# A change to a kernel

A Trainium2 kernel in raw Bass. Each change is traced through the code before it is run; then its result is given, and at the end why.

## The inputs

From the reference program:

~~~python
D_MODEL = 2048
BATCH = 1
SEQ = 256
DEPTH = 1
HEAD_DIM = 128
A_Q_HEADS = 8
A_KV_HEADS = 2
A_GROUP = A_Q_HEADS // A_KV_HEADS
A_HALF_WINDOW = 128
B_PATTERNS = ((128, 1), (512, 4), (2048, 16))
B_GROUPS = 3
B_HEADS_PER_GROUP = 4
B_HEADS = B_GROUPS * B_HEADS_PER_GROUP
B_HALF_SPAN = 64
N_BUCKETS = 32
MAX_DISTANCE = 1024
N_ATTN_HEADS = A_Q_HEADS + B_HEADS
PEER_HEADS = 8
PEER_NKEYS = 128
PEER_EXPERTS = PEER_NKEYS * PEER_NKEYS
PEER_QDIM = 256
PEER_TOPK = 16
PEER_TOKEN_BLOCK = 128
EPS = 1e-6
A_Q_W = A_Q_HEADS * HEAD_DIM
A_KV_W = A_KV_HEADS * HEAD_DIM
B_W = B_HEADS * HEAD_DIM
B_OUT_W = B_HEADS_PER_GROUP * HEAD_DIM
IN_WIDTH = A_Q_W + 2 * A_KV_W + 3 * B_W + 2 * D_MODEL
kernel_name = "hybrid_gated_swa_dilated_peer"
_drawn_inputs = setup_inputs
def setup_inputs(seed: int = 0) -> dict:
    key = jax.random.key(seed)
    ks = jax.random.split(key, 16)
    f32 = jnp.float32
    nrm = lambda k, shape, scale: jax.random.normal(k, shape, f32) * scale
    return {
        "x": nrm(ks[0], (BATCH, SEQ, D_MODEL), 1.0),
        "rel_bias": nrm(ks[1], (N_BUCKETS, N_ATTN_HEADS), 0.5),
        "norm_mix_g": 1.0 + nrm(ks[2], (DEPTH, D_MODEL), 0.01),
        "w_in": nrm(ks[3], (DEPTH, D_MODEL, IN_WIDTH), D_MODEL ** -0.5),
        "sink_a": nrm(ks[4], (DEPTH, A_Q_HEADS), 0.5),
        "w_oa": nrm(ks[5], (DEPTH, A_Q_W, D_MODEL), A_Q_W ** -0.5),
        "w_ob": nrm(ks[6], (DEPTH, B_OUT_W, D_MODEL), B_OUT_W ** -0.5),
        "w_out": nrm(ks[7], (DEPTH, D_MODEL, D_MODEL), D_MODEL ** -0.5),
        "norm_ffn_g": 1.0 + nrm(ks[8], (DEPTH, D_MODEL), 0.01),
        "peer_wq": nrm(ks[9], (DEPTH, D_MODEL, PEER_HEADS * PEER_QDIM), D_MODEL ** -0.5),
        "peer_keys": nrm(ks[10], (DEPTH, PEER_HEADS, 2, PEER_NKEYS, PEER_QDIM // 2), (PEER_QDIM // 2) ** -0.5),
        "peer_u": nrm(ks[11], (DEPTH, PEER_EXPERTS, D_MODEL), D_MODEL ** -0.5),
        "peer_v": nrm(ks[12], (DEPTH, PEER_EXPERTS, D_MODEL), PEER_HEADS ** -0.5),
        "norm_final_g": 1.0 + nrm(ks[13], (D_MODEL,), 0.01),
    }
def setup_inputs(seed=0):
    import zlib
    import numpy as np
    out = dict(_drawn_inputs(seed))
    spreads = {}
    factors = {'norm_mix_g': 6.396, 'sink_a': 8.0, 'norm_ffn_g': 22.984, 'norm_final_g': 30.776}
    for name, (base, spread) in spreads.items():
        noise = np.random.default_rng([zlib.crc32(name.encode()), seed]).standard_normal(out[name].shape)
        drawn = base * np.exp(spread * noise) if base else spread * noise
        out[name] = __import__('jax').numpy.asarray(drawn.astype(out[name].dtype))
    for name, factor in factors.items():
        out[name] = (out[name] * factor).astype(out[name].dtype)
    return out
~~~

## The kernel

This version passes the check below. Parts that the changes do not touch are left out, as marked.

~~~python
from contextlib import ExitStack
import numpy as np
import concourse.bass as bass
from concourse import mybir
F32 = mybir.dt.float32
F32R = mybir.dt.float32r
BF16 = mybir.dt.bfloat16
U32 = mybir.dt.uint32
ALU = mybir.AluOpType
ACT = mybir.ActivationFunctionType
AX = mybir.AxisListType
P = 128
T = 256
TT = T // P
D = 2048
KT = D // P
HD = 128
A_Q, A_KV = 8, 2
A_GROUP = A_Q // A_KV
B_G, B_S = 3, 4
B_H = B_G * B_S
HEADS = A_Q + B_H
B_PATTERNS = ((128, 1), (512, 4), (2048, 16))
N_BUCKETS, MAX_DISTANCE = 32, 1024
SCALE = HD ** -0.5
PH, NK, TOPK = 8, 128, 16
HC = 2 * PH
EPS = 1e-6
# ... lines 29 to 31 left out
RAW, LOS = 4, 2
BODY = 4
N_QK, N_V, N_GATE = A_Q + B_H + A_KV + B_H, A_KV + B_H, 2 * KT
CHUNKS = {"qk": 2 * N_QK, "v": 2 * N_V, "gate": 2 * N_GATE, "oa": KT, "ob": KT // 2,
          "out": 2 * KT, "pq": 2 * HC, "u": 2 * NK, "down": 2 * NK}
BLOCKS = {"qk": N_QK, "v": N_V, "gate": N_GATE, "oa": KT, "ob": KT, "out": KT, "pq": HC, "u": NK}
CHUNK0, BLOCK0 = {}, {}
_c = _b = 0
for _n in CHUNKS:
    CHUNK0[_n], BLOCK0[_n] = _c, _b
    _c += CHUNKS[_n]
    _b += BLOCKS.get(_n, 0)
# ... lines 44 to 50 stand in the diff
    half = N_BUCKETS // 2
    exact = half // 2
    n = np.abs(delta)
    nf = np.maximum(n, 1).astype(np.float32)
    large = exact + (np.log(nf / np.float32(exact)) / np.float32(np.log(MAX_DISTANCE / exact))
                     * np.float32(half - exact)).astype(np.int32)
    bucket = np.where(delta > 0, half, 0) + np.where(n < exact, n, np.minimum(large, half - 1))
    rows = np.zeros((N_ROWS, N_DELTA), np.float32)
    rows[bucket, np.arange(N_DELTA)] = 1.0
    rows[N_BUCKETS] = np.where(n <= 128, 0.0, NEG)
# ... lines 61 to 67 stand in the diff
    for g in range(B_G):
        kinds[1 + g, A_Q + g * B_S:A_Q + (g + 1) * B_S] = 1.0
    return kinds
UR = TT * PH + 1
U0 = UR + 2
J_KEPT = 2 * U0 - 1
PAIRS = T // 2
# ... lines 75 to 80 stand in the diff
        self.eng, self.sem, self.base, self.n, self.it, self.per, self.first = eng, sem, 0, 0, None, 0, 0
    def loop(self, it, per, first=0):
        self.it, self.per, self.first, self.n = it, per, first, 0
    def end_loop(self, count):
        assert self.n == self.per, (self.n, self.per)
        self.base += self.per * count
        self.it, self.n = None, 0
    def did(self, ins):
        ins.then_inc(self.sem, 1)
        self.n += 1
        return ins
    def wait(self):
        at = self.base + self.n
        self.eng.wait_ge(self.sem, at if self.it is None else self.it * self.per + (at - self.first * self.per))
# ... lines 95 to 101 stand in the diff
            if s >= lag or not (isinstance(it, int) and it == 0):
                f(it, s - lag)
    def first(it, s):
# ... lines 105 to 118 stand in the diff
    for s in range(BODY):
        carried_out(left, s)
    if steps:
        steps.flat()
def carried_out(left, s):
    for f, lag, count in left:
        if s < lag:
            f(count, s - lag)
def build(nc, A, out):
    with ExitStack() as ctx:
        def sem(name):
            return ctx.enter_context(nc.semaphore(name))
        total = nc.sbuf_bytes_remaining // 32 * 32 - 32
        ctx.enter_context(nc.sbuf_tensor("slab", [P, total], mybir.dt.uint8))
        base = nc.sbuf_base - total
        KB = 1024
        RING, MOVE = base, base + 40 * KB
        ARENA = MOVE + 32 * KB
        MISC = ARENA + 128 * KB
        end = base + total
        def at(name, off, shape, dt=F32):
            return nc.alloc_sbuf_tensor_at(name, shape, dt, offset=off)
# ... lines 141 to 143 left out
        move = at("move", MOVE, [P, KT, 2 * T], F32R)
        misc = [MISC]
        def small(name, shape, dt=F32):
            n = int(np.prod(shape[1:])) * 4
            t = at(name, misc[0], shape, dt)
            misc[0] += -(-n // 32) * 32
            assert misc[0] <= end, name
            return t
        upper = [small(f"upper{i}", [P, T]) for i in range(2)]
# ... lines 153 to 159 stand in the diff
        neg_sinks = small("neg_sinks", [P, A_Q])
        stat = small("stat", [P, 8])
        group_max = small("group_max", [P, TT, B_G])
        one_at = misc[0]
        gate_t = small("gate_t", [P, T])
        rstd_in = nc.alloc_sbuf_tensor_at("rstd_in", [P, T], F32, offset=one_at)
        one_i = small("one_i", [P, 2, P])
        one_j = [small(f"one_j{i}", [P, 2, P]) for i in range(2)]
        zero = nc.alloc_sbuf_tensor_at("zero", [P, 512], BF16, offset=ident_at)
        iota128 = nc.alloc_sbuf_tensor_at("iota128", [P, P], F32, offset=ident_at + 2 * P * 4)
        act_hi = [at(f"act_hi{i}", one_at + i * KB, [P, T], F32R) for i in range(2)]
        act_lo = [at(f"act_lo{i}", one_at + (2 + i) * KB, [P, T], F32R) for i in range(2)]
        qk = at("qk", ARENA, [P, N_QK, T])
        v_nat = at("v_nat", ARENA + 34 * KB, [P, TT, N_V, HD])
        gates = at("gates", ARENA + 48 * KB, [P, 2 * KT, T])
        bias = at("bias", ARENA + 80 * KB, [P, HEADS, N_BIAS])
        prob = at("prob", ARENA + 110 * KB, [P, 2, B_G, T])
# ... lines 177 to 180 left out
        x_t = at("x_t", ARENA + 48 * KB, [P, KT, T])
        x_sq = at("x_sq", ARENA + 64 * KB, [P, KT, T])
        rows_sb = at("rows_sb", ARENA + 116 * KB, [N_ROWS, N_DELTA])
# ... lines 184 to 194 stand in the diff
        x1 = at("x1", ARENA + 16 * KB, [P, KT, T])
        sq1 = [at(f"sq1{i}", ARENA + (108 + i) * KB, [P, T]) for i in range(2)]
        h2 = at("h2", ARENA + 48 * KB, [P, KT, T])
        x1_nat = at("x1_nat", ARENA + 64 * KB, [P, TT, D])
# ... lines 199 to 223 left out
        ps = [ctx.enter_context(nc.psum_tensor(f"ps{i}", [P, 512], F32)) for i in range(8)]
        line_dram = nc.dram_tensor("line_scratch", [HEADS * N_DELTA], F32)
        x1_dram = nc.dram_tensor("x1_scratch", [P, TT * D], F32)
        small_in, g_in, const_in, x_in = sem("small_in"), sem("g_in"), sem("const_in"), [sem(f"x_in{q}") for q in range(4)]
        keys_in, x_again_in, bias_in = sem("keys_in"), sem("x_again_in"), sem("bias_in")
        raw_landed = [sem(f"raw_landed{i}") for i in range(RAW)]
# ... lines 230 to 232 left out
        upper_ready = sem("upper_ready")
        block_summed = sem("block_summed")
        dve_step = sem("dve_step")
# ... lines 236 to 242 stand in the diff
        norm_ready, norm_hi, move_ready = sem("norm_ready"), sem("norm_hi"), sem("move_ready")
        vt_turned, vn_ready = sem("vt_turned"), sem("vn_ready")
        q_staged, v_staged = sem("q_staged"), sem("v_staged")
# ... lines 246 to 268 left out
        def flat(ap):
            return ap.rearrange("p a t -> p (a t)")
        def pick1(t, i):
            return flat(t[:, bass.ds(i, 1), :])
        @block.sync
        def _(sp):
            def load(name, it, s, first=False):
                c = CHUNK0[name] + BODY * it + s
                if not first:
# ... lines 278 to 310 stand in the diff
                with sp.Fori(0, CHUNKS[name] // BODY) as it:
                    for s in range(BODY):
                        load(name, it, s)
                if name == "oa":
                    sp.wait_ge(att_ready, 4)
                    sp.dma_start(x_again[:], A["x_t"]).then_inc(x_again_in, 16)
# ... lines 317 to 321 left out
            sp.wait_ge(merged_lo, KT + 4)
            sp.dma_start(keys_sb[:], A["keys"]).then_inc(keys_in, 16)
            sp.wait_ge(x1_copied, 8)
            sp.dma_start(x1_dram.ap(), x1_nat[:].rearrange("p a d -> p (a d)")).then_inc(x1_out, 16)
# ... lines 326 to 333 left out
            sp.wait_ge(x1_out, 16)
            sp.wait_ge(move_free, 1)
            sp.dma_start(x2[:].rearrange("p a d -> p (a d)"), x1_dram.ap()).then_inc(x2_in, 16)
# ... lines 337 to 339 left out
            sp.wait_ge(act_lo_ready, 40)
            sp.dma_start(g_final[:], spread(A["g_final"], D)).then_inc(g_final_in, 16)
# ... lines 342 to 344 left out
            for n in range(2 * TT):
                sp.wait_ge(y_ready, n + 1)
                tt, half = n // 2, slice(n % 2 * D // 2, (n % 2 + 1) * D // 2)
                sp.dma_start(out[tt * P:(tt + 1) * P, half], y[:, tt, half]).then_inc(y_out, 16)
# ... lines 349 to 358 stand in the diff
                nc.gpsimd.tensor_copy(q_now[:, 0, :], pick1(qk, h)).then_inc(q_staged, 1)
            with pool.Fori(0, B_S) as s:
                pool.wait_ge(scores_done, s + A_Q + 1)
                heads = qk[:, A_Q:A_Q + B_H, :].rearrange("p (g s) t -> p g s t", s=B_S)
# ... lines 363 to 370 left out
            pool.wait_ge(gated_a, KT + 2)
            with pool.Fori(0, KT // 4) as it:
                for e in range(4):
                    n = it * 4 + e
                    pool.wait_ge(block_summed, n + BLOCK0["ob"] + 3)
                    pool.wait_ge(sig_ready, KT)
                    nc.gpsimd.tensor_tensor(merged[e][:], merged[e][:], pick1(gates, n + KT), ALU.mult).then_inc(gated_b, 1)
                    pool.wait_ge(gated_b, n + 1)
                    nc.gpsimd.tensor_tensor(merged[e][:], merged[e][:], pick1(gates, n), ALU.add).then_inc(merged_ready, 1)
            nc.gpsimd.iota(iota16[:], [[1, TOPK]], base=0, channel_multiplier=0,
                           allow_small_or_imprecise_dtypes=True).then_inc(iota_ready, 1)
            pool.wait_ge(move_ready, 8)
# ... lines 383 to 385 left out
            rows = top_i[:].rearrange("p t h c k -> p (t h) c k")
# ... lines 387 to 406 left out
        def _(a):
            def hi_of(cb, it, s):
                slot = s % RAW
                a.wait_ge(raw_landed[slot], it * 16 + (cb // 4 + s // 4) * 16 + 16)
                a.wait_ge(chunk_used, it * BODY + cb + s + 1)
                nc.scalar.copy(hi[slot][:], raw[slot][:]).then_inc(hi_ready, 1)
            def upper_of(b, e, used, multiplied_to=None, bank=None):
                a.wait_ge(chunk_used, used + RAW)
                if multiplied_to is not None:
                    a.wait_ge(multiplied, multiplied_to)
                a.wait_ge(block_summed, b + 1)
                nc.scalar.copy(upper[e][:], ps[e if bank is None else bank][:, T:2 * T]).then_inc(upper_ready, 1)
            def body(name, it, after=None, used_by=None):
                c0, b0 = CHUNK0[name], BLOCK0[name]
                for s in range(BODY):
                    hi_of(c0, it, s + 2)
                    if name == "oa":
                        upper_of(it * 4 + b0 + s, s % 2, it * BODY + c0 + s + 1)
                    elif name == "ob":
                        for e in range(2):
                            upper_of(it * 8 + b0 + 2 * s + e, e, it * BODY + c0 + s + 1, bank=((s + 1) % 2) * 2 + e)
                    elif s % 2:
                        upper_of(it * 2 + b0 + s // 2, s // 2, it * BODY + c0 + s + 1,
                                 it * 2 + s // 2 - J_KEPT + 1 if used_by else None)
                    if after:
                        after(it, s)
# ... lines 433 to 464 stand in the diff
                    a.wait_ge(vt_turned, n + 3)
                    nc.scalar.copy(v_nat[:, :, bass.ds(n, 1), :].rearrange("p t a d -> p t (a d)"),
                                   ps[6 + e][:, 0:T].rearrange("p (t d) -> p t d", t=TT)).then_inc(vn_ready, 1)
            left = run(a, body, "v", (keep_v, 3), carry=True)
            def heads_a(h, s):
# ... lines 470 to 476 left out
                if s == 2:
                    a.wait_ge(prob_turned, h + 2)
                    nc.scalar.copy(prob_t[:, 0, :, :], ps[3][:].rearrange("p (k q) -> p k q", k=TT)).then_inc(prob_copied, 1)
                if s == 3:
                    a.wait_ge(pv_done, h + 1)
                    nc.scalar.copy(pick1(qk, h), ps[5][:, 0:T]).then_inc(o_ready, 1)
# ... lines 483 to 485 left out
            def slot(s4, last=False):
                def heads_b(half):
                    def f(it, s):
                        if last and half == 1 and s < 3:
                            lo_, hi_ = ATT_PARTS[s]
                            if s == 0:
                                a.wait_ge(bias_used, 1)
                            nc.scalar.copy(att[:, lo_:hi_, 0:T], qk[:, lo_:hi_, :]).then_inc(att_hi, 1)
                        if half == 0 and s == 3:
                            a.wait_ge(max_ready, s4 + A_Q + 1)
                            for u in range(2):
                                nc.scalar.activation(prob[:, u, :, :], prob[:, u, :, :], ACT.Exp, bias=stat[:, u:u + 1],
                                                     accum_out=stat[:, 2 + u:3 + u]).then_inc(exp_done, 1)
                        if half == 1 and s == 2:
                            a.wait_ge(prob_turned, s4 + A_Q + 2)
                            for g in range(B_G):
                                nc.scalar.copy(prob_t[:, g, :, :], ps[2 + g][:].rearrange("p (k q) -> p k q", k=TT)
                                               ).then_inc(prob_copied, 1)
                        if half == 1 and s == 3:
                            a.wait_ge(pv_done, s4 + A_Q + 1)
                            nc.scalar.copy(pick1(qk, s4 + A_Q), ps[5][:, 0:T]).then_inc(o_ready, 1)
# ... lines 507 to 618 left out
        def _(v):
            me = Steps(v, dve_step)
            did, wait = me.did, me.wait
            def lo_of(cb, it, s):
                v.wait_ge(hi_ready, it * BODY + cb + s + 1)
                v.wait_ge(chunk_used, it * BODY + cb + s - LOS + 1 + RAW)
                nc.vector.tensor_tensor(lo[s % LOS][:], raw[s % RAW][:], hi[s % RAW][:].bitcast(F32), ALU.subtract
                                        ).then_inc(lo_ready, 1)
            def sum_of(b, bank, dst, up=None):
                v.wait_ge(upper_ready, b + 1)
                nc.vector.tensor_tensor(dst, ps[bank][:, 0:T], upper[bank if up is None else up][:], ALU.add
                                        ).then_inc(block_summed, 1)
            def normed_sum_of(b, bank, dst):
                v.wait_ge(upper_ready, b + 1)
                nc.vector.tensor_tensor(upper[bank][:], ps[bank][:, 0:T], upper[bank][:], ALU.add).then_inc(halves_added, 1)
                v.wait_ge(halves_added, b + 1)
                nc.vector.tensor_tensor(dst, upper[bank][:], rstd_in[:], ALU.mult).then_inc(block_summed, 1)
            def rsqrt_of(m, w, r, n):
                nc.vector.reciprocal(w, m).then_inc(inv_ready, 1)
                v.wait_ge(root_ready, n)
                for o, x0, x1_ in ((w, r, r), (w, w, m)):
                    did(nc.vector.tensor_tensor(o, x0, x1_, ALU.mult))
                    wait()
                did(nc.vector.tensor_scalar(w, w, -0.5, 1.5, ALU.mult, ALU.add))
                wait()
                did(nc.vector.tensor_tensor(r, r, w, ALU.mult))
                wait()
            def normed(src, dst, g):
                def scale(q):
                    for k in range(4 * q, 4 * q + 4):
                        nc.vector.scalar_tensor_tensor(out=dst[:, k, :], in0=src[:, k, :], scalar=g[:, k:k + 1],
                                                       in1=rstd[:], op0=ALU.mult, op1=ALU.mult).then_inc(norm_ready, 1)
                def split(q):
                    v.wait_ge(norm_hi, q + 1)
                    nc.vector.tensor_tensor(move[:, 4 * q:4 * q + 4, T:2 * T], dst[:, 4 * q:4 * q + 4, :],
                                            move[:, 4 * q:4 * q + 4, 0:T].bitcast(F32), ALU.subtract).then_inc(move_ready, 1)
# ... lines 655 to 662 left out
            def settle():
                v.sem_inc(settled, 1)
            def body(name, it, after=None):
                for s in range(BODY):
                    lo_of(CHUNK0[name], it, s + 1)
                    if after:
                        after(it, s)
            v.sem_inc(block_summed, 2)
            v.sem_inc(top_ready, 2)
            v.sem_inc(gated_a, 2)
            v.sem_inc(merged_lo, 4)
            v.sem_inc(sq_added, 2)
            v.sem_inc(gated, 2)
# ... lines 676 to 706 stand in the diff
                if s % 2:
                    n, e = it * 2 + s // 2, s // 2 % 2
                    v.wait_ge(vt_turned, n + 1)
# ... lines 710 to 718 stand in the diff
                    normed_sum_of(n + BLOCK0["gate"], s // 2 % 2, pick1(gates, n))
            def divided(n, w):
                did(nc.vector.reciprocal(stat[:, 6:8], stat[:, 2:4]))
                wait()
# ... lines 723 to 729 stand in the diff
                if s or not isinstance(h, int):
                    keep_gate(h, s - 1)
                if s == 0:
# ... lines 733 to 736 left out
                    wait()
                    did(nc.vector.tensor_reduce(stat[:, 0:2], prob[:, :, 0, :], AX.X, ALU.max, negate=True))
                    wait()
                    nc.vector.tensor_scalar(stat[:, 0:2], stat[:, 0:2], neg_sinks[:, bass.ds(h, 1)], None, ALU.min
                                            ).then_inc(max_ready, 1)
                if s == 1:
                    v.wait_ge(exp_done, h * 3 + 3)
                    did(nc.vector.tensor_tensor(stat[:, 2:4], stat[:, 2:4], stat[:, 4:6], ALU.add))
                    wait()
# ... lines 746 to 752 left out
            def slot(s4, last=False):
                def heads_b(half):
                    def f(it, s):
                        if half == 0 and s < 3:
                            if s == 0:
                                v.wait_ge(scores_done, s4 + A_Q + 2)
                                v.wait_ge(prob_turned, s4 + A_Q + 1)
                            for u in range(2):
                                biased(s4 + (A_Q + s * B_S), s, u, 2 + s, P - u * P)
                            wait()
                            did(nc.vector.tensor_reduce(group_max[:, :, s], prob[:, :, s, :], AX.X, ALU.max))
                        if half == 0 and s == 2:
                            wait()
                            nc.vector.tensor_reduce(stat[:, 0:2], group_max[:], AX.X, ALU.max, negate=True
                                                    ).then_inc(max_ready, 1)
                            if last:
                                v.sem_inc(bias_used, 1)
                        if half == 1 and s == 0:
                            v.wait_ge(exp_done, s4 * 2 + 3 * A_Q + 2)
                            divided(s4, B_G)
                        keep_gate(it, s - 1)
                        if last and half == 1 and s > 0:
                            split_att(s - 1)
# ... lines 776 to 789 left out
            def gate_a(it, s):
# ... lines 791 to 793 left out
                v.wait_ge(block_summed, n + BLOCK0["oa"] + 3)
                v.wait_ge(sig_ready, n + 1)
                nc.vector.tensor_tensor(pick1(gates, n), merged[e][:], pick1(gates, n), ALU.mult).then_inc(gated_a, 1)
            left = [(keep_gate, 1, N_GATE // 2), (lambda it, s: split_att(3), 1, 0)]
            left = run(v, body, "oa", (gate_a, 1), carried=left, carry=True)
            def gate_b(it, s):
                for e in range(2):
# ... lines 801 to 803 left out
                    if isinstance(n, int) and n == 0:
                        v.wait_ge(gated_a, KT + 2)
                    sum_of(n + BLOCK0["ob"], ((s + 1) % 2) * 2 + e, m[:], up=e)
            def split_b(it, s):
                for e in range(2):
                    n = it * 8 + (2 * s + e)
                    v.wait_ge(merged_hi, n + 1)
                    nc.vector.tensor_tensor(move[:, bass.ds(n, 1), T:2 * T].rearrange("p a t -> p (a t)"),
                                            merged[s % 2 * 2 + e][:],
                                            move[:, bass.ds(n, 1), 0:T].rearrange("p a t -> p (a t)").bitcast(F32),
# ... lines 814 to 820 stand in the diff
                    n = it * 2 + s // 2
                    sum_of(n + BLOCK0["out"], s // 2 % 2, pick1(x1, n))
                    v.wait_ge(block_summed, n + BLOCK0["out"] + 3)
                    nc.vector.tensor_tensor(pick1(x1, n), pick1(x1, n), pick1(x_again, n), ALU.add).then_inc(x1_ready, 1)
            def add_square(it, s):
                if s % 2:
# ... lines 827 to 829 left out
                    nc.vector.tensor_tensor(ssq[:], ssq[:], sq1[s // 2 % 2][:], ALU.add).then_inc(sq_added, 1)
            run(v, body, "out", (keep_x1, 1), (add_square, 2), carried=left)
            v.wait_ge(ssq_sum, 2)
            did(nc.vector.tensor_scalar(mean[:], ps[5][:, 0:T], 1.0 / D, EPS, ALU.mult, ALU.add))
            wait()
# ... lines 835 to 865 left out
            left = run(v, body, "pq", (keep_query, 1), (rank, 4), steps=me, per=16, carry=True)
# ... lines 867 to 1001 left out
            for tt in range(TT):
                v.wait_ge(down_done, tt + 1)
                for c in range(4):
                    x = x2[:, tt, c * 512:(c + 1) * 512]
                    nc.vector.tensor_tensor(x, ps[4 * tt + c][:], x, ALU.add).then_inc(x2_ready, 1)
            v.wait_ge(g_final_in, 16)
            for tt in range(TT):
# ... lines 1009 to 1011 left out
                wait()
                rsqrt_of(m, w, r, 3 + tt)
                for c in range(2):
                    half = slice(c * D // 2, (c + 1) * D // 2)
                    nc.vector.scalar_tensor_tensor(out=y[:, tt, half], in0=x2[:, tt, half], scalar=r, in1=g_final[:, half],
# ... lines 1017 to 1024 stand in the diff
                        return nc.tensor.matmul(ps[bank][:, 0:T], lo[lslot][:, col:col + P], m[:, 0:T], start=False,
                                                stop=False, skip_group_check=True)
                    if last:
                        low()
                        ins = high()
                    else:
# ... lines 1031 to 1037 stand in the diff
                        b = it * 4 + (b0 + s)
                        items = [(s % 2, k * P, src[:, k, :], k == 0, k == 7) for k in range(8)]
                    elif name == "ob":
                        b = it * 8 + (b0 + 2 * s)
                        items = [((s + 1) % 2 * 2 + e, (4 * e + k) * P, src[:, A_Q + k, :], k == 0, k == 3) for e in range(2) for k in range(4)]
                    else:
                        b = it * 2 + (b0 + s // 2)
                        half = s % 2
                        items = [(s // 2, k * P, src[:, 8 * half + k, :], half == 0 and k == 0, half == 1 and k == 7)
                                 for k in range(8)]
                    if before:
                        before(it, s)
# ... lines 1050 to 1056 stand in the diff
                body(name, it, after=after)
            pe.sem_inc(chunk_used, RAW)
            pe.sem_inc(vt_turned, 2)
            pe.sem_inc(scores_done, 1)
# ... lines 1061 to 1094 stand in the diff
                    pe.wait_ge(block_summed, n + (BLOCK0["v"] + 3))
                    pe.wait_ge(vn_ready, n + 1)
# ... lines 1097 to 1103 stand in the diff
                for g in range(q):
                    for u in range(2):
                        ins = nc.tensor.matmul(ps[banks + g][:, u * T:(u + 1) * T], q_now[:, g, u * P:(u + 1) * P], k(g),
                                               start=True, stop=True)
                ins.then_inc(scores_done, 1)
            def turn_p(n, groups, bank):
                pe.wait_ge(prob_ready, n * 2 + 2)
                for g in range(groups):
                    for k in range(TT):
                        for u in range(2):
                            ins = nc.tensor.transpose(ps[bank + g][:, k * T + u * P:k * T + (u + 1) * P],
                                                      prob[:, u, g, k * P:(k + 1) * P], ident[:])
                ins.then_inc(prob_turned, 1)
            def times_v(n, copied, groups, val):
                pe.wait_ge(prob_copied, copied)
                pe.wait_ge(o_ready, n + 1)
                for g in range(groups):
                    for k in range(TT):
                        ins = nc.tensor.matmul(ps[5][:, 0:T], val(g, k), prob_t[:, g, k, :], start=g == 0 and k == 0,
                                               stop=g == groups - 1 and k == TT - 1)
                ins.then_inc(pv_done, 1)
# ... lines 1125 to 1161 left out
            for n in range(8):
                if n >= TURNS:
                    pe.wait_ge(x1_copied, n - TURNS + 1)
                for k in range(4):
                    ins = nc.tensor.transpose(ps[TURN_BANKS[n % TURNS]][:, k * P:(k + 1) * P],
# ... lines 1167 to 1184 left out
            left = run(pe, pq_body, "pq", (score_keys, 2), carry=True)
# ... lines 1186 to 1189 left out
            for n, t in enumerate((found_g[:], found_ij[:, 0, :, :], found_ij[:, 1, :, :])):
                for tt in range(TT):
                    ins = nc.tensor.transpose(ps[4 + n][:, tt * P:(tt + 1) * P], t[:, tt, :], ident[:])
                ins.then_inc(found_turned, 1)
            body("u", UR + 1)
            def spread_gates(it, s):
# ... lines 1196 to 1199 left out
                for u in range(2):
                    ins = nc.tensor.matmul(ps[2 + s % 2][:, u * P:(u + 1) * P], one_i[:, u, :], one_j[s % 2][:, u, :],
# ... lines 1202 to 1214 left out
            def down(s, tt, last=False):
                r = s // 2
                for n, (a, w) in enumerate(((act_hi[r], hi[s]), (act_hi[r], lo[s % LOS]), (act_lo[r], hi[s]))):
                    for c in range(2):
                        stop = last and n == 2
                        ins = nc.tensor.matmul(ps[4 * tt + 2 * (s % 2) + c][:], a[:, tt * P:(tt + 1) * P],
# ... lines 1221 to 1227 left out
            def down_body(it, steps):
                for s in steps:
                    down_there(it, s)
                    for tt in range(TT):
                        ins = down(s, tt)
                    ins.then_inc(chunk_used, 1)
# ... lines 1234 to 1239 left out
            for tt in range(TT):
                down(2, tt, last=True)
                down(3, tt, last=True).then_inc(down_done, 1)
# ... lines 1243 to 1249 stand in the diff
    if order is not None:
        b = b[order]
    b = b.reshape(b.shape[0], P, k)
# ... lines 1253 to 1257 left out
def kernel(**inputs):
# ... lines 1259 to 1265 left out
    x_t = np.ascontiguousarray(f["x"][0].reshape(T, KT, P).transpose(2, 1, 0))
    arrays = {
        "x_t": x_t,
        "g_mix": np.ascontiguousarray(f["norm_mix_g"][0].reshape(KT, P).T),
# ... lines 1270 to 1276 stand in the diff
        "sink_a": f["sink_a"][0],
        "keys": np.ascontiguousarray(f["peer_keys"][0].reshape(HC, NK, HD).transpose(2, 0, 1)),
        "w_qk": columns(w_in, np.concatenate([qa, qb, ka, kb])),
        "w_v": columns(w_in, np.concatenate([va, vb])),
# ... lines 1281 to 1294 left out
~~~

## The check

Each version is built for the chip and then run in the instruction-level simulator with its race detector on. The run must end, and the outputs must be finite and agree with the reference within bounds. A version can fail by a data race, a semaphore race, a deadlock, NaN or inf, wrong values, a read of memory that it has not written, or a refusal by the build. The simulator fills memory that was never written with NaN and refuses most reads of bytes that still belong to an earlier tile.

## Change 1, to the kernel above

~~~diff
--- before.py
+++ after.py
@@ -44,7 +44,6 @@
 N_BIAS = 384
 N_DELTA = 512
 SLANT = 4
-FLIP0 = CHUNKS["qk"] // BODY - HEADS // 2
 N_ROWS = N_BUCKETS + 1 + B_G
 def bias_rows():
     delta = np.arange(N_DELTA) - (T - 1)
@@ -61,7 +60,7 @@
     for g, (window, d) in enumerate(B_PATTERNS):
         inside = (delta % d == 0) & (n <= window // 2 // d * d)
         rows[N_BUCKETS + 1 + g] = np.where(inside, 0.0, NEG)
-    return rows
+    return np.ascontiguousarray(rows[:, ::-1])
 def head_kinds():
     kinds = np.zeros((1 + B_G, HEADS), np.float32)
     kinds[0, :A_Q] = 1.0
@@ -75,6 +74,7 @@
 UG = U0 + PAIRS // BODY
 TURN_BANKS = (2, 3, 4, 6, 7)
 TURNS = len(TURN_BANKS)
+BARE = 3
 ATT_PARTS = ((0, 4), (4, 8), (8, A_Q + B_S - 1), (A_Q + B_S - 1, A_Q + B_S))
 class Steps:
     def __init__(self, eng, sem):
@@ -95,7 +95,7 @@
     def flat(self):
         self.base += self.n
         self.n = 0
-def run(eng, body, name, *fs, steps=None, per=0, carried=(), carry=False):
+def run(eng, body, name, *fs, steps=None, per=0, carried=(), carry=False, peel=1):
     count = CHUNKS[name] // BODY
     def late(it, s):
         for f, lag in fs:
@@ -105,14 +105,16 @@
         carried_out(carried, s)
         late(it, s)
     body(name, 0, first)
+    for it in range(1, peel):
+        body(name, it, late)
     if steps:
         steps.flat()
-    with eng.Fori(1, count) as it:
+    with eng.Fori(peel, count) as it:
         if steps:
-            steps.loop(it, per, 1)
+            steps.loop(it, per, peel)
         body(name, it, late)
     if steps:
-        steps.end_loop(count - 1)
+        steps.end_loop(count - peel)
     left = [(f, lag, count) for f, lag in fs]
     if carry:
         return left
@@ -153,7 +155,6 @@
         ident_at = misc[0]
         ident = small("ident", [P, P])
         ones = small("ones", [P, P])
-        flip = small("flip", [P, P])
         g_mix = small("g_mix", [P, KT])
         g_ffn = small("g_ffn", [P, KT])
         sinks = small("sinks", [P, A_Q])
@@ -184,11 +185,9 @@
         table_sb = at("table_sb", ARENA + 118 * KB, [N_ROWS, HEADS])
         line_sb = at("line_sb", ARENA + 110 * KB, [HEADS, N_DELTA])
         ssq = at("ssq", ARENA + 122 * KB, [P, T])
-        ssq_b = at("ssq_b", ARENA + 126 * KB, [P, T])
         mean = at("mean", ARENA + 123 * KB, [P, T])
         rstd = at("rstd", ARENA + 124 * KB, [P, T])
         work = at("work", ARENA + 125 * KB, [P, T])
-        hankel = at("hankel", ARENA + 48 * KB, [P, HEADS, N_BIAS])
         att = at("att", ARENA + 80 * KB, [P, A_Q + B_S, 2 * T], F32R)
         merged = [at(f"merged{i}", ARENA + (104 + i) * KB, [P, T]) for i in range(4)]
         x_again = at("x_again", ARENA, [P, KT, T])
@@ -236,7 +235,7 @@
         consts = sem("consts")
         settled = sem("settled")
         line_sum, line_ready, line_out = sem("line_sum"), sem("line_ready"), sem("line_out")
-        bias_flipped, bias_ready = sem("bias_flipped"), sem("bias_ready")
+        rescaled = sem("rescaled")
         sq_ready, ssq_ready, ssq_sum = sem("sq_ready"), sem("ssq_ready"), sem("ssq_sum")
         inv_ready, root_ready = sem("inv_ready"), sem("root_ready")
         x_hi, halves_added = sem("x_hi"), sem("halves_added")
@@ -278,33 +277,36 @@
                     sp.wait_ge(lo_ready, c - RAW + 1)
                 src = A["w_" + name][bass.ds(BODY * it + s, 1), :, :].rearrange("a p n -> p (a n)")
                 sp.dma_start(raw[s][:], src).then_inc(raw_landed[s], 16)
+            def load_x(q):
+                sp.dma_start(x_t[:, 4 * q:4 * q + 4, :], A["x_t"][:, 4 * q:4 * q + 4, :]).then_inc(x_in[q], 16)
             sp.dma_start(g_mix[:], A["g_mix"]).then_inc(g_in, 16)
-            for q in range(4):
-                sp.dma_start(x_t[:, 4 * q:4 * q + 4, :], A["x_t"][:, 4 * q:4 * q + 4, :]).then_inc(x_in[q], 16)
+            load_x(0)
             load("qk", 0, 0, first=True)
+            load_x(1)
+            load_x(2)
             load("qk", 0, 1, first=True)
+            load_x(3)
+            load("qk", 0, 2, first=True)
+            load("qk", 0, 3, first=True)
             sp.dma_start(rows_sb[:], A["bias_rows"]).then_inc(small_in, 16)
             sp.dma_start(table_sb[0:N_BUCKETS, :], A["rel_bias"]).then_inc(small_in, 16)
             sp.dma_start(table_sb[N_BUCKETS:N_ROWS, :], A["head_kinds"]).then_inc(small_in, 16)
-            load("qk", 0, 2, first=True)
-            load("qk", 0, 3, first=True)
-            sp.dma_start(flip[:], A["flip"]).then_inc(const_in, 16)
             sp.dma_start(ident[:], A["ident"]).then_inc(const_in, 16)
             sp.dma_start(g_ffn[:], A["g_ffn"]).then_inc(const_in, 16)
             sp.dma_start(sinks[:], spread(A["sink_a"], A_Q)).then_inc(const_in, 16)
+            for s in range(BODY):
+                load("qk", 1, s)
             sp.wait_ge(line_ready, 1)
             sp.dma_start(line_dram.ap().rearrange("(h m) -> h m", h=HEADS), line_sb[:]).then_inc(line_out, 16)
             for s in range(BODY):
-                load("qk", 1, s)
+                load("qk", 2, s)
             sp.wait_ge(line_out, 16)
-            sp.wait_ge(move_ready, 4)
-            sp.wait_ge(ssq_ready, 2)
             for n in range(HEADS // SLANT):
-                sp.dma_start(hankel[:, n * SLANT:(n + 1) * SLANT, :], slant(line_dram, n * SLANT, SLANT)
+                sp.dma_start(bias[:, n * SLANT:(n + 1) * SLANT, :], slant(line_dram, n * SLANT, SLANT)
                              ).then_inc(bias_in, 16)
                 for s in range(BODY):
-                    load("qk", n + 2, s)
-            with sp.Fori(HEADS // SLANT + 2, CHUNKS["qk"] // BODY) as it:
+                    load("qk", n + 3, s)
+            with sp.Fori(HEADS // SLANT + 3, CHUNKS["qk"] // BODY) as it:
                 for s in range(BODY):
                     load("qk", it, s)
             for name in ("v", "gate", "oa", "ob"):
@@ -349,10 +351,7 @@
             sp.wait_ge(y_out, 16 * 2 * TT)
         @block.gpsimd
         def _(pool):
-            for q in range(4):
-                part = x_t[:, 4 * q:4 * q + 4, :]
-                pool.wait_ge(x_in[q], 16)
-                nc.gpsimd.tensor_tensor(x_sq[:, 4 * q:4 * q + 4, :], part, part, ALU.mult).then_inc(sq_ready, 1)
+            pool.wait_ge(rescaled, 1)
             pool.wait_ge(block_summed, BLOCK0["v"] + 2)
             with pool.Fori(0, A_Q) as h:
                 pool.wait_ge(scores_done, h + 1)
@@ -433,32 +432,30 @@
             for ring in (vn_ready, score_ready, top_kept):
                 a.sem_inc(ring, 2)
             a.sem_inc(o_ready, 1)
+            nc.scalar.preload_act_table(ACT.Sqrt)
             a.wait_ge(g_in, 16)
             for k in range(KT):
                 if k % 4 == 0:
                     a.wait_ge(x_in[k // 4], 16)
-                if k == 8:
-                    hi_of(0, 0, 0)
+                if k in (4, 8):
+                    hi_of(0, 0, k // 4 - 1)
                 nc.scalar.activation(move[:, k, 0:T], x_t[:, k, :], ACT.Copy, scale=g_mix[:, k:k + 1]).then_inc(x_hi, 1)
-            hi_of(0, 0, 1)
-            a.sem_inc(bias_ready, 2)
+            def square_x(it, s):
+                if s < 2:
+                    for q in (2 * s, 2 * s + 1):
+                        part = slice(4 * q, 4 * q + 4)
+                        nc.scalar.activation(x_sq[:, part, :], x_t[:, part, :], ACT.Square).then_inc(sq_ready, 1)
             def line_and_root(it, s):
-                if s == 0:
+                if s == 1:
                     a.wait_ge(line_sum, 1)
                     nc.scalar.copy(line_sb[:], ps[6][0:HEADS, :]).then_inc(line_ready, 1)
-                if s == 2:
+                if s == 3:
                     a.wait_ge(inv_ready, 1)
                     nc.scalar.activation(rstd_in[:], work[:], ACT.Sqrt).then_inc(root_ready, 1)
-            def keep_bias(it, s):
-                if s % 2:
-                    h = (it - FLIP0) * 2 + s // 2
-                    a.wait_ge(bias_flipped, h + 1)
-                    nc.scalar.copy(pick1(bias, h), ps[6 + s // 2][:, 0:N_BIAS]).then_inc(bias_ready, 1)
-            body("qk", 0, line_and_root)
-            with a.Fori(1, FLIP0) as it:
+            body("qk", 0, square_x)
+            body("qk", 1, line_and_root)
+            with a.Fori(2, CHUNKS["qk"] // BODY) as it:
                 body("qk", it)
-            with a.Fori(FLIP0, CHUNKS["qk"] // BODY) as it:
-                body("qk", it, keep_bias)
             def keep_v(it, s):
                 if s % 2:
                     n, e = it * 2 + s // 2, s // 2 % 2
@@ -676,31 +673,53 @@
             v.sem_inc(multiplied, 2)
             nc.vector.memset(ones[:], 1.0).then_inc(consts, 1)
             v.wait_ge(g_in, 16)
-            for k in range(KT):
+            def x_lo(k):
                 v.wait_ge(x_hi, k + 1)
                 ins = nc.vector.scalar_tensor_tensor(out=move[:, k, T:2 * T], in0=x_t[:, k, :], scalar=g_mix[:, k:k + 1],
                                                      in1=move[:, k, 0:T].bitcast(F32), op0=ALU.mult, op1=ALU.subtract)
                 if k % 4 == 3:
                     ins.then_inc(move_ready, 1)
-                if k == 7:
-                    lo_of(0, 0, 0)
-            def norm1(it, s):
-                if s in (-3, -2):
-                    half = s + 3
-                    v.wait_ge(sq_ready, 2 * half + 2)
-                    nc.vector.tensor_reduce((ssq, ssq_b)[half][:], x_sq[:, 8 * half:8 * half + 8, :].rearrange("p k t -> p t k"),
-                                            AX.X, ALU.add).then_inc(ssq_ready, 1)
-                if s == -1:
-                    v.wait_ge(ssq_sum, 1)
-                    did(nc.vector.tensor_scalar(mean[:], ps[5][:, 0:T], 1.0 / D, EPS, ALU.mult, ALU.add))
-                    wait()
-                    rsqrt_of(mean[:], work[:], rstd_in[:], 1)
+            for k in range(4):
+                x_lo(k)
+            lo_of(0, 0, 0)
+            for k in range(4, 8):
+                x_lo(k)
+            def rest_of_x(it, s):
+                if not isinstance(it, int) or it:
+                    return
+                if s == 0:
+                    for k in range(8, KT):
+                        x_lo(k)
+                if s == 2:
+                    for q in range(2):
+                        v.wait_ge(sq_ready, 2 * q + 2)
+                        did(nc.vector.tensor_tensor(x_sq[:, 8 * q:8 * q + 4, :], x_sq[:, 8 * q:8 * q + 4, :],
+                                                    x_sq[:, 8 * q + 4:8 * q + 8, :], ALU.add))
+                if s == 3:
+                    wait()
+                    did(nc.vector.tensor_tensor(x_sq[:, 0:4, :], x_sq[:, 0:4, :], x_sq[:, 8:12, :], ALU.add))
+                    wait()
+                    nc.vector.tensor_tensor(x_sq[:, 0:2, :], x_sq[:, 0:2, :], x_sq[:, 2:4, :], ALU.add).then_inc(ssq_ready, 1)
+            def norm1():
+                v.wait_ge(ssq_sum, 1)
+                did(nc.vector.tensor_scalar(mean[:], ps[5][:, 0:T], 1.0 / D, EPS, ALU.mult, ALU.add))
+                wait()
+                rsqrt_of(mean[:], work[:], rstd_in[:], 1)
+                v.wait_ge(block_summed, BARE + 2)
+                nc.vector.tensor_tensor(qk[:, 0:BARE, :], qk[:, 0:BARE, :],
+                                        rstd_in[:].unsqueeze(1).to_broadcast([P, BARE, T]), ALU.mult).then_inc(rescaled, 1)
+                v.sem_inc(halves_added, BARE)
             def keep_qk(it, s):
                 if s % 2:
                     n = it * 2 + s // 2
-                    normed_sum_of(n + BLOCK0["qk"], s // 2 % 2, pick1(qk, n))
-            left = run(v, body, "qk", (keep_qk, 1), carried=[(norm1, 3, 0)], carry=True)
-            v.wait_ge(const_in, 16 * 4)
+                    if isinstance(n, int):
+                        sum_of(n + BLOCK0["qk"], s // 2 % 2, pick1(qk, n))
+                    else:
+                        normed_sum_of(n + BLOCK0["qk"], s // 2 % 2, pick1(qk, n))
+                if s == 2 and isinstance(it, int) and it == 1:
+                    norm1()
+            left = run(v, body, "qk", (rest_of_x, 0), (keep_qk, 1), carry=True, peel=2)
+            v.wait_ge(const_in, 16 * 3)
             did(nc.vector.tensor_scalar(neg_sinks[:], sinks[:], -1.0, None, ALU.mult))
             me.flat()
             def keep_vt(it, s):
@@ -710,9 +729,10 @@
                     normed_sum_of(n + BLOCK0["v"], e, v_t[e][:])
             left = run(v, body, "v", (keep_vt, 1), carried=left, carry=True)
             def biased(h, g, u, bank, off):
+                rows = bias[:, bass.ds(h, 1), N_BIAS - off - T:N_BIAS - off]
                 did(nc.vector.scalar_tensor_tensor(
-                    out=prob[:, u, g, :], in0=ps[bank][:, u * T:(u + 1) * T], scalar=SCALE,
-                    in1=flat(bias[:, bass.ds(h, 1), off:off + T]), op0=ALU.mult, op1=ALU.add))
+                    out=prob[:, u, g, ::-1], in0=ps[bank][:, u * T:(u + 1) * T][:, ::-1], scalar=SCALE,
+                    in1=flat(rows), op0=ALU.mult, op1=ALU.add))
             def keep_gate(it, s):
                 if s % 2:
                     n = it * 2 + s // 2
@@ -723,7 +743,7 @@
                 for u in range(2):
                     nc.vector.tensor_scalar(prob[:, u, 0:w, :], prob[:, u, 0:w, :], stat[:, 6 + u:7 + u], None, ALU.mult
                                             ).then_inc(prob_ready, 1)
-            v.wait_ge(bias_ready, HEADS + 2)
+            v.wait_ge(bias_in, 16 * (HEADS // SLANT))
             def heads_a(h, s):
                 if isinstance(h, int):
                     carried_out(left, s)
@@ -814,7 +834,7 @@
                                             ALU.subtract).then_inc(merged_lo, 1)
             left = run(v, body, "ob", (gate_b, 1), (split_b, 2), carried=left, carry=True)
             nc.vector.memset(ssq[:], 0.0).then_inc(ssq_ready, 1)
-            v.wait_ge(ssq_ready, 3)
+            v.wait_ge(ssq_ready, 2)
             v.wait_ge(x_again_in, 16)
             def keep_x1(it, s):
                 if s % 2:
@@ -1017,8 +1037,10 @@
                                                    op0=ALU.mult, op1=ALU.mult).then_inc(y_ready, 1)
         @block.tensor
         def _(pe):
-            def products(slot, lslot, items):
+            def products(slot, lslot, items, there=None):
                 for n, (bank, col, m, first, last) in enumerate(items):
+                    if there:
+                        there(n)
                     def high():
                         return nc.tensor.matmul(ps[bank][:], hi[slot][:, col:col + P], m, start=first, stop=last)
                     def low():
@@ -1031,7 +1053,7 @@
                         high()
                         ins = low()
                 ins.then_inc(chunk_used, 1)
-            def body(name, it, src=move, after=None, before=None):
+            def body(name, it, src=move, after=None, before=None, there=None):
                 c0, b0 = CHUNK0[name], BLOCK0[name]
                 for s in range(BODY):
                     if name == "oa":
@@ -1050,7 +1072,7 @@
                     pe.wait_ge(lo_ready, it * BODY + (c0 + s + 1))
                     if name in ("oa", "ob") or s % 2 == 0:
                         pe.wait_ge(block_summed, b if name == "ob" else b + 1)
-                    products(s % RAW, s % LOS, items)
+                    products(s % RAW, s % LOS, items, there(s) if there else None)
                     if after:
                         after(it, s)
             def after_body(name, it, after):
@@ -1061,34 +1083,32 @@
             pe.sem_inc(prob_turned, 1)
             pe.sem_inc(key_scores, 2)
             pe.sem_inc(gates_spread, 2)
-            pe.wait_ge(consts, 1)
-            pe.wait_ge(small_in, 16 * 3)
-            nc.tensor.matmul(ps[6][0:HEADS, :], table_sb[:], rows_sb[:], start=True, stop=True).then_inc(line_sum, 1)
             def norm_there(first):
                 def f(it, s):
                     if s < 2:
                         pe.wait_ge(move_ready, first + 2 * s + 2)
                 return f
-            def sum_squares(it, s):
-                if s == 1:
+            def x_there(s):
+                def f(n):
+                    if s < 2 and n % 4 == 0:
+                        pe.wait_ge(move_ready, 2 * s + n // 4 + 1)
+                return f
+            def line_and_squares(it, s):
+                if s == 0:
+                    pe.wait_ge(small_in, 16 * 3)
+                    nc.tensor.matmul(ps[6][0:HEADS, :], table_sb[:], rows_sb[:], start=True, stop=True).then_inc(line_sum, 1)
+                if s == 2:
+                    pe.wait_ge(consts, 1)
+                    pe.wait_ge(ssq_ready, 1)
                     for half in range(2):
-                        pe.wait_ge(ssq_ready, half + 1)
-                        ins = nc.tensor.matmul(ps[5][:, 0:T], ones[:], (ssq, ssq_b)[half][:], start=half == 0, stop=half == 1)
+                        ins = nc.tensor.matmul(ps[5][:, 0:T], ones[:], x_sq[:, half, :], start=half == 0, stop=half == 1)
                     ins.then_inc(ssq_sum, 1)
-            body("qk", 0, before=norm_there(0), after=sum_squares)
-            with pe.Fori(1, FLIP0) as it:
+            body("qk", 0, there=x_there)
+            body("qk", 1, after=line_and_squares)
+            with pe.Fori(2, CHUNKS["qk"] // BODY) as it:
                 body("qk", it)
-            def flip_bias(it, s):
-                if s % 2 == 0:
-                    h = (it - FLIP0) * 2 + s // 2
-                    pe.wait_ge(bias_ready, h + 1)
-                    nc.tensor.matmul(ps[6 + s // 2][:, 0:N_BIAS], flip[:], pick1(hankel, h), start=True, stop=True
-                                     ).then_inc(bias_flipped, 1)
             pe.wait_ge(line_ready, 1)
-            pe.wait_ge(const_in, 16 * 4)
-            pe.wait_ge(bias_in, 16 * (HEADS // SLANT))
-            with pe.Fori(FLIP0, CHUNKS["qk"] // BODY) as it:
-                body("qk", it, after=flip_bias)
+            pe.wait_ge(const_in, 16 * 3)
             def turn_v(it, s):
                 if s % 2:
                     n, e = it * 2 + s // 2, s // 2 % 2
@@ -1097,7 +1117,6 @@
                     for tt in range(TT):
                         ins = nc.tensor.transpose(ps[6 + e][:, tt * P:(tt + 1) * P], v_t[e][:, tt * P:(tt + 1) * P], ident[:])
                     ins.then_inc(vt_turned, 1)
-            pe.wait_ge(bias_ready, HEADS + 2)
             left = run(pe, after_body, "v", (turn_v, 2), carry=True)
             def scores(n, q, k, banks):
                 pe.wait_ge(q_staged, n + 1)
@@ -1243,7 +1262,7 @@
 def spread(ap, n):
     return bass.AP(ap.tensor, 0, [[0, P], [1, n]])
 def slant(line, h, n):
-    return bass.AP(line, h * N_DELTA, [[1, P], [N_DELTA, n], [1, N_BIAS]])
+    return bass.AP(line, h * N_DELTA + 1, [[1, P], [N_DELTA, n], [1, N_BIAS]])
 def columns(w, order=None):
     k, n = w.shape
     b = w.reshape(k // P, P, n // P, P).transpose(2, 1, 0, 3)
@@ -1270,7 +1289,6 @@
         "g_ffn": np.ascontiguousarray(f["norm_ffn_g"][0].reshape(KT, P).T),
         "g_final": f["norm_final_g"],
         "ident": np.eye(P, dtype=np.float32),
-        "flip": np.ascontiguousarray(np.eye(P, dtype=np.float32)[::-1]),
         "bias_rows": bias_rows(),
         "head_kinds": head_kinds(),
         "rel_bias": f["rel_bias"],
~~~

### Trace

1. Diff in order, without judgement.
- `FLIP0`, `flip`, `hankel`, `ssq_b`, `bias_flipped` and `bias_ready` go. `BARE = 3` and `rescaled` arrive. `bias_rows` is reversed along its delta axis.
- `run` gains `peel`: bodies 1..peel-1 are unrolled with Python ints, and the Fori starts at `peel`.
- Sync: the x and qk loads interleave, `const_in` drops to 3 loads, and the slanted line goes straight into `bias` (80..110 KB of the arena). Two waits are removed.
- Pool: the squares go, and a wait on `rescaled` comes in.
- Scalar: `Square` into `x_sq`, `line_and_root` in body 1, no `keep_bias`.
- Vector: `x_lo`, `rest_of_x`, `norm1`, a two-way `keep_qk` with `peel=2`, a reversed `biased`, and the `ssq_ready` wait 3 becomes 2.
- Tensor: `x_there`, `line_and_squares` on ps5 and ps6, no flip matmuls.
- `slant` starts at offset 1.

2. Are the bias indices still right? The old line index j meant delta j-255, and the reversed index m means 256-m. With `slant` at +1, bias[p,h,c] is f(255-p-c), and the largest index is 1+127+383 = 511, inside 512. For off=128 the slice is 0..256, and output t=255-c gets f(t-p). For off=0 the slice is 128..384, giving f(t-p-128). The old values were f(off+t-p-128), the same. The output and in0 are reversed together, so their elements still pair. A step of -1 is an ordinary element step. Whether the slicing syntax accepts `::-1` is not visible in the printed lines.

3. Is `bias` free when the DMA writes it? It is 20*384*4 = 30720 bytes, 80..110 KB. `x_t` is 48..64, `x_sq` 64..80 and `line_sb` starts at 110. The removed waits on `move_ready` and `ssq_ready` guarded `hankel` lying over `x_t` and `x_sq`, which no longer applies. `bias_in` reaches 16*5, and Vector waits for exactly that before heads_a.

4. Body 0, x side. Scalar converts k 0..3, hi 0, k 4..7, hi 1, k 8..15. Vector does x_lo 0..3, lo 0, x_lo 4..7, then in body 0 lo 1 and x_lo 8..15. PE chunk 0 waits for `move_ready` 1 and 2, and chunk 1 for 3 and 4. Vector's lo 2 needs `chunk_used` 5, which is chunk 0. No cycle appears.

5. Squares. Scalar at s=0 and s=1 raises `sq_ready` to 4. Vector at s=2 waits 2 and then 4, adds the two halves, and at s=3 calls `wait()` before each dependent add; the last add raises `ssq_ready` to 1. PE waits for 1 before reading `x_sq[:, 0:2]`. Scalar's `upper_of` for block 0 precedes the second squares and needs only `chunk_used` 6, so that part proceeds.

6. Body 1. PE chunk 4, then the line matmul into ps6 after `small_in` 48. Scalar at s=1 needs `chunk_used` 10, then copies the line, so `line_ready` rises. Sync can then load chunk 8, which Scalar needs only at s=2. PE after chunk 6 raises `ssq_sum`. Vector at s=3 has done lo 8 and enters `norm1`; Scalar reaches the `Sqrt` after chunk 9 lands (it needs `lo_ready` 6) and chunk 7 is used. Both are available, so `root_ready` rises. `block_summed` must be 5: preset 2 plus blocks 0, 1, 2, all summed by then.

7. Does `halves_added` stay level? `normed_sum_of` increments it once and waits for `b + 1`. Blocks 0..2 use `sum_of` and give none, so `v.sem_inc(halves_added, BARE)` supplies 3. At Fori it=2, `keep_qk(it, -1)` has n = 2*2-1 = 3 as a register expression, so the normed branch runs: count 3+1 = 4 against a wait for 4. A middle trip, it=9: n=17 and n=18, levels 18 and 19, equal to the waits. The last trip, it=16: n=31 and n=32, levels 32 and 33. Good to here.

8. What of the last block, n=33? N_QK is 8+12+2+12 = 34, CHUNKS["qk"] is 68, and count is 68//4 = 17, a Python int. `left = [(f, lag, count) for f, lag in fs]` carries it. In the "v" run, `first` calls `carried_out(carried, 0)`, which calls `keep_qk(17, -1)`. There s%2 is 1 and n = 34-1 = 33, a Python int. So `if isinstance(n, int): sum_of(...)` is taken: the test meant for the peeled blocks also catches the carried one. Block 33, the last key head of part B, is stored without `rstd_in`; nothing rescales it, because `norm1` only multiplies `qk[:, 0:BARE, :]`. `halves_added` is not incremented and stays at 33.

9. What follows? The first v block calls `normed_sum_of(n + BLOCK0["v"], ...)` with n=0 and BLOCK0["v"] = 34. Its first instruction raises `halves_added` to 34; then `v.wait_ge(halves_added, b + 1)` wants 35. The only printed increments are that instruction on Vector itself and the single `sem_inc` of 3. Vector's stream stops at this wait, so it cannot supply another. `block_summed` and `lo_ready` stop rising, and PE, Scalar and Sync then stall on their own waits. The printed presets on Vector do not include `halves_added`. A hidden surplus is unlikely, since `b + 1` is what makes each wait guard its own add.

10. Remaining places. PE keeps `line_ready` before turn_v writes ps6. The pool's `rescaled` wait precedes its reads of the first three heads. `ssq_ready` ends at 2: one from body 0 and one from the memset, matching the new wait. `const_in` 48 matches three loads. `x_sq` under `gates` is reused only after the v blocks. `preload_act_table` takes a function; the Trainium skill does not say more of it.

11. Ranking. The unscaled block 33 is a wrong value, but the run never reaches an output, because the same branch leaves `halves_added` one short and Vector waits for 35 at the first v block on every schedule. No earlier race was found in the traced start. The forecast is a hang.

Verdict before the run: it deadlocks (chance of passing: 4 in 100).

### Result

The version deadlocked.

~~~text
DeadlockException: Deadlock detected!
simulate(): machine quiescent with 6 timeline(s) still parked — deadlock:
  Core 0: DVE waits for an instruction of its own.
  The program has branches, so an instruction said to be still to come may never run.
  Core 0: DVE is stuck at I-2397 (TensorTensor, kernel.py:632): halves_added (Sem132) is 34 and must be >= 35. DVE I-2421 (TensorTensor, kernel.py:630) would add 1, but comes 10 instructions after this wait, on the same engine; 14 more instructions would add to it.
  Core 0: PE is stuck at I-4306 (EventSemaphore, just before kernel.py:1118): block_summed (Sem118) is 36 and must be >= 37. DVE I-2397 (TensorTensor, kernel.py:632) would add 1, but DVE is stuck at it; 61 more instructions would add to it.
  Core 0: PL is stuck at I-6240 (FusedRegOps, just before kernel.py:358): scores_done (Sem140) is 1 and must be >= 2. PE I-4416 (Matmult, kernel.py:1125) would add 1, but comes 86 instructions after I-4306, where PE is stuck; 3 more instructions would add to it.
  Core 0: ACT is stuck at I-6268 (FusedRegOps, just before kernel.py:463): vt_turned (Sem136) is 2 and must be >= 3. PE I-4308 (Matmult, kernel.py:1118) would add 1, but comes 2 instructions after I-4306, where PE is stuck; 3 more instructions would add to it.
  Core 0: SP is stuck at I-6195 (FusedRegOps, just before kernel.py:279): lo_ready (Sem115) is 72 and must be >= 73. DVE I-2400 (TensorTensor, kernel.py:622) would add 1, but comes 2 instructions after I-2397, where DVE is stuck; 95 more instructions would add to it.
~~~

## Trying a fix

Steps 8 and 9 found this fault: the carried block 33 takes `sum_of`, so `halves_added` is 34 where DVE needs 35. The other engines wait behind DVE. The repair must limit the unscaled branch to the `BARE` blocks that `norm1` rescales and counts.

~~~diff
--- before.py
+++ after.py
@@ -713,5 +713,5 @@
                 if s % 2:
                     n = it * 2 + s // 2
-                    if isinstance(n, int):
+                    if isinstance(n, int) and n < BARE:
                         sum_of(n + BLOCK0["qk"], s // 2 % 2, pick1(qk, n))
                     else:
~~~

Blocks 0 to 2 still take `sum_of`; block 33 now takes `normed_sum_of`, raises `halves_added` to 34 and is scaled by `rstd_in`. The first v block then reaches its 35. No storage is added. The remaining risk is what the hang hid: the reversed `biased` operands, the direct `bias` load, and the later `ssq_ready` count. The printed indices and counts agree, so a pass is likely. Chance of passing: 85 in 100.

The patched version failed with a data race.

~~~text
RaceCondition: Single-core race (core 0)
WRITE(gate_t_70) without proper synchronization with prior op WRITE(iota128_76) which is Pool instruction #96, but this WRITE is only synchronized with Pool instructions through #94.
Prior Instruction I-921 :  PL Iota wait:S[found_turned]>=3 out=[dt.float32@iota128_76_set:[[128, 128], [1, 128]]] pattern=[[1, 128]] base=0 channel_multiplier=0  update:S[iota_ready]++1
Current Instruction I-2066 : ACT TensorCopy wait:S[found_turned]>=3 out=[dt.float32@gate_t_70_set:[[256, 128], [1, 256]]] in=[dt.float32@ps4_set:[[512, 128], [1, 256]]]  update:S[experts_ready]++1
~~~

### A second try, on top of the first

The first fault is gone and a second one that it hid now shows: ACT writes `gate_t` with no ordering against Pool's Iota write of `iota128`. That tile starts at `ident_at + 2 * P * 4`, 1024 bytes on, and takes 512 bytes. The change deletes `flip`, whose 512 bytes it used. Now `g_mix` 64, `g_ffn` 64, `sinks`, `neg_sinks`, `stat` and `group_max` 32 each fill 256 bytes there, and `gate_t` begins inside the tile. Both instructions wait only for `found_turned` 3, so neither follows the other. A repair needs 512 bytes that no live tile shares. Allocating `iota128` with `small` after `one_j` also spares `stat` and the others, which a semaphore would not.

~~~diff
--- before.py
+++ after.py
@@ -168,5 +168,5 @@
         one_j = [small(f"one_j{i}", [P, 2, P]) for i in range(2)]
         zero = nc.alloc_sbuf_tensor_at("zero", [P, 512], BF16, offset=ident_at)
-        iota128 = nc.alloc_sbuf_tensor_at("iota128", [P, P], F32, offset=ident_at + 2 * P * 4)
+        iota128 = small("iota128", [P, P])
         act_hi = [at(f"act_hi{i}", one_at + i * KB, [P, T], F32R) for i in range(2)]
         act_lo = [at(f"act_lo{i}", one_at + (2 + i) * KB, [P, T], F32R) for i in range(2)]
~~~

`iota128` now starts 4 KB after `one_at`: `gate_t`, `one_i` and both `one_j` take 1 KB each, and `act_hi` with `act_lo` ends at the same byte. The 512 bytes added equal those that `flip` gave up, so the total is that of the passing kernel. `zero` still covers only `ident` and `ones`. A left-out alias or a later fault is the risk left; the run had already reached the expert stage, so a pass is likely. Chance of passing: 88 in 100.

The patched version passed the check.

The patched version passed; it was not run on a chip. The patch cures both faults at the cost of the 512 bytes that dropping `flip` had freed. The `BARE` hunk alone ended the hang; the `iota128` hunk ran only together with it. "Both instructions wait only for `found_turned` 3" is true of their own waits but does not alone leave them unordered, since earlier waits in each queue count too. The message settles it: ACT is ordered after Pool only through #94, and the Iota is #96. The Iota and the copy into `gate_t` stand in left-out lines, so the message alone shows them.

## Why change 1 failed

The first rule comes from the code and the message: an in-order engine cannot meet its own wait with a later instruction. Before change 1 every qk block took `normed_sum_of`, so each block supplied its own increment and was scaled. A chip would hang too: the Trainium skill's page on debugging hangs lists an unsatisfiable set of semaphore waits as a cause.

The second rule: tensors placed by offset over the same bytes need an order between one engine's write and another's read or write of those bytes, and an order helps only where the earlier value is no longer needed. The Trainium skill's architecture overview calls unsynchronised concurrent access to the same memory a real hazard. Before the change these bytes were those of `flip`, which the printed code uses only to flip the bias in the qk stage, so no tile that ACT writes lay under `iota128`.

The trace in hindsight. The forecast of a hang was right, and steps 7 to 9 decided it. Step 2's doubt about `::-1` is settled for the builder, since the program reached the simulator, and the pass of the patched version bears out the reversed values. Step 9's guess that no hidden surplus exists is settled by the 34.

One fault was missed. Step 1 lists the removal of `flip`, but no later step asks what is placed at a fixed offset from `ident_at`. The tensors after `ones` moved down 512 bytes while `iota128` stayed, so it came to lie over `g_mix` to `group_max` and the first 256 bytes of `gate_t`. The hang hid the race until the first try.

To carry over. When a peeled loop selects a branch by whether the index is a Python int, run the carried-out last trip too, and recount every semaphore whose target assumes one increment per block. When a buffer is removed or resized, look for tensors placed at a fixed offset over it or over what moves with it.
